# Bidirectional gated-recurrence mixer layer followed by a convolutional feed-forward block

A Trainium2 kernel in Tile, and a series of changes to it. Each change is traced through the code, then its result is given.

The kernel streams weight chunks by DMA into `raw`, splits them on ScalarE and VectorE into `whi` and `wlo`, and multiplies them on TensorE into the six `pg` PSUM slots. Each `gemm` or `gemm_t` calls `step()` between its sub-tiles, which pops one queued piece of other work from `soon`, or from `later` when `soon` is empty. The recurrence scores of a head group go through `diag`, seven `level` steps and `across` into `Sd` and `So`, and `one` then multiplies these by `v`, using the two `tp` PSUM slots. Data dependencies follow the order in which the code traces accesses, slots come from the pools by tag, and `keep_in_program_order` pins the TensorE instructions to code order. The residual and norm steps lead to the feed-forward GEMMs and the final stores.

## The reference

~~~python
import jax, jax.numpy as jnp
from jax import lax
import numpy as np
D_MODEL = 2048
BATCH = 1
SEQ = 256
DEPTH = 1
N_MIXERS = 2
N_A_LAYERS = (DEPTH + N_MIXERS - 1) // N_MIXERS
N_B_LAYERS = DEPTH // N_MIXERS
HGRN_EXPAND = 128
HGRN_HEADS = D_MODEL // HGRN_EXPAND
HGRN_KEY_DIM = HGRN_HEADS * HGRN_EXPAND
HGRN_HEAD_V = D_MODEL // HGRN_HEADS
CHUNK = 64
CONV_WIDTH = 3
FFN_DIM = 5632
EPS = 1e-6
kernel_name = "bidir_hgrn2_shortconv_convffn_hybrid"
def rmsnorm(x, w):
    x32 = x.astype(jnp.float32)
    y = x32 * lax.rsqrt(jnp.mean(x32 * x32, axis=-1, keepdims=True) + EPS)
    return (y * w.astype(jnp.float32)).astype(x.dtype)
def dwconv3(z, w):
    L = z.shape[1]
    zp = jnp.pad(z, ((0, 0), (1, 1), (0, 0)))
    return w[0] * zp[:, :L] + w[1] * zp[:, 1:L + 1] + w[2] * zp[:, 2:]
def chunked_gated_recurrence(q, k, log_f, v):
    N, H, L, K = q.shape
    V = v.shape[-1]
    n_chunks = L // CHUNK
    def to_chunks(t):
        return t.reshape(N, H, n_chunks, CHUNK, t.shape[-1]).transpose(2, 0, 1, 3, 4)
    causal_in_chunk = jnp.tril(jnp.ones((CHUNK, CHUNK), dtype=bool))[:, :, None]
    def step(S, inp):
        qi, ki, gi, vi = inp
        b = jnp.cumsum(gi, axis=2)
        inter = jnp.einsum('nhtk,nhkv->nhtv', qi * jnp.exp(b), S)
        diff = b[:, :, :, None, :] - b[:, :, None, :, :]
        decay = jnp.exp(jnp.where(causal_in_chunk, diff, -jnp.inf))
        scores = jnp.einsum('nhtk,nhsk,nhtsk->nhts', qi, ki, decay)
        intra = jnp.einsum('nhts,nhsv->nhtv', scores, vi)
        b_last = b[:, :, -1]
        k_dec = ki * jnp.exp(b_last[:, :, None, :] - b)
        S_new = jnp.exp(b_last)[..., None] * S + jnp.einsum('nhck,nhcv->nhkv', k_dec, vi)
        return S_new, inter + intra
    S0 = jnp.zeros((N, H, K, V), jnp.float32)
    _, o = lax.scan(step, S0, (to_chunks(q), to_chunks(k), to_chunks(log_f), to_chunks(v)))
    return o.transpose(1, 2, 0, 3, 4).reshape(N, H, L, V)
def hgrn2_mixer(h, w_in, w_out, g_norm_w, lb_fwd, lb_bwd):
    B_, L, _ = h.shape
    K, D = HGRN_KEY_DIM, D_MODEL
    u = h @ w_in
    q, f_f, f_b, v, g = jnp.split(u, [K, 2 * K, 3 * K, 3 * K + D], axis=-1)
    q = jax.nn.silu(q)
    def gates(f_raw, lb):
        f = lb + (1.0 - lb) * jax.nn.sigmoid(f_raw.astype(jnp.float32))
        return 1.0 - f, jnp.log(f)
    k_f, lf_f = gates(f_f, lb_fwd)
    k_b, lf_b = gates(f_b, lb_bwd)
    def heads(t, d):
        return t.reshape(t.shape[0], L, HGRN_HEADS, d).transpose(0, 2, 1, 3).astype(jnp.float32)
    rev = lambda t: t[:, ::-1]
    qs = heads(jnp.concatenate([q, rev(q)], axis=0), HGRN_EXPAND)
    ks = heads(jnp.concatenate([k_f, rev(k_b)], axis=0), HGRN_EXPAND)
    ls = heads(jnp.concatenate([lf_f, rev(lf_b)], axis=0), HGRN_EXPAND)
    vs = heads(jnp.concatenate([v, rev(v)], axis=0), HGRN_HEAD_V)
    o = chunked_gated_recurrence(qs, ks, ls, vs)
    o = o[:B_] + o[B_:, :, ::-1]
    o = o.transpose(0, 2, 1, 3)
    gh = g.reshape(B_, L, HGRN_HEADS, HGRN_HEAD_V)
    o = rmsnorm(o, g_norm_w) * jax.nn.silu(gh.astype(jnp.float32))
    return o.reshape(B_, L, D).astype(h.dtype) @ w_out
def short_conv_mixer(h, w_in, w_conv, w_out):
    u = h @ w_in
    gate_b, gate_c, x_in = jnp.split(u, 3, axis=-1)
    z = dwconv3(gate_c * x_in, w_conv)
    return (gate_b * z) @ w_out
def conv_ffn(h, w_in, w_conv, w_out):
    up = dwconv3(h @ w_in, w_conv)
    gate, val = jnp.split(up, 2, axis=-1)
    return (jax.nn.silu(gate) * val) @ w_out
def setup_inputs(seed: int = 0) -> dict:
    key = jax.random.key(seed)
    ks = jax.random.split(key, 16)
    D, K, F = D_MODEL, HGRN_KEY_DIM, FFN_DIM
    nrm = lambda k, shape, scale: jax.random.normal(k, shape, jnp.float32) * scale
    return {
        "x": nrm(ks[0], (BATCH, SEQ, D), 1.0),
        "hgrn_w_in": nrm(ks[1], (N_A_LAYERS, D, 3 * K + 2 * D), D ** -0.5),
        "hgrn_w_out": nrm(ks[2], (N_A_LAYERS, D, D), D ** -0.5),
        "hgrn_gnorm": 1.0 + nrm(ks[3], (N_A_LAYERS, HGRN_HEAD_V), 0.02),
        "hgrn_lower_bounds": nrm(ks[4], (2, N_A_LAYERS, K), 1.0),
        "sconv_w_in": nrm(ks[5], (N_B_LAYERS, D, 3 * D), D ** -0.5),
        "sconv_w_conv": nrm(ks[6], (N_B_LAYERS, CONV_WIDTH, D), CONV_WIDTH ** -0.5),
        "sconv_w_out": nrm(ks[7], (N_B_LAYERS, D, D), D ** -0.5),
        "ffn_w_in": nrm(ks[8], (DEPTH, D, 2 * F), D ** -0.5),
        "ffn_w_conv": nrm(ks[9], (DEPTH, CONV_WIDTH, 2 * F), CONV_WIDTH ** -0.5),
        "ffn_w_out": nrm(ks[10], (DEPTH, F, D), F ** -0.5),
        "norm_pre_mix": 1.0 + nrm(ks[11], (DEPTH, D), 0.02),
        "norm_post_mix": 1.0 + nrm(ks[12], (DEPTH, D), 0.02),
        "norm_pre_ffn": 1.0 + nrm(ks[13], (DEPTH, D), 0.02),
        "norm_post_ffn": 1.0 + nrm(ks[14], (DEPTH, D), 0.02),
    }
def reference(x, hgrn_w_in, hgrn_w_out, hgrn_gnorm, hgrn_lower_bounds,
              sconv_w_in, sconv_w_conv, sconv_w_out,
              ffn_w_in, ffn_w_conv, ffn_w_out,
              norm_pre_mix, norm_post_mix, norm_pre_ffn, norm_post_ffn):
    lb = jnp.cumsum(jax.nn.softmax(hgrn_lower_bounds.astype(jnp.float32), axis=1), axis=1)
    lb = lb - lb[:, :1]
    for i in range(DEPTH):
        j = i // N_MIXERS
        h = rmsnorm(x, norm_pre_mix[i])
        if i % N_MIXERS == 0:
            m = hgrn2_mixer(h, hgrn_w_in[j], hgrn_w_out[j], hgrn_gnorm[j], lb[0, j], lb[1, j])
        else:
            m = short_conv_mixer(h, sconv_w_in[j], sconv_w_conv[j], sconv_w_out[j])
        x = x + rmsnorm(m, norm_post_mix[i])
        h = rmsnorm(x, norm_pre_ffn[i])
        x = x + rmsnorm(conv_ffn(h, ffn_w_in[i], ffn_w_conv[i], ffn_w_out[i]), norm_post_ffn[i])
    return x
_drawn_inputs = setup_inputs
def setup_inputs(seed=0):
    import zlib
    import numpy as np
    out = dict(_drawn_inputs(seed))
    spreads = {}
    factors = {'hgrn_gnorm': 3.392, 'norm_post_mix': 3.532, 'norm_pre_ffn': 3.352, 'norm_post_ffn': 4.829}
    for name, (base, spread) in spreads.items():
        noise = np.random.default_rng([zlib.crc32(name.encode()), seed]).standard_normal(out[name].shape)
        drawn = base * np.exp(spread * noise) if base else spread * noise
        out[name] = __import__('jax').numpy.asarray(drawn.astype(out[name].dtype))
    for name, factor in factors.items():
        out[name] = (out[name] * factor).astype(out[name].dtype)
    return out
~~~

## The kernel

This version passes the check below.

~~~python
from collections import deque
from contextlib import ExitStack
import numpy as np
import concourse.bass as bass
import concourse.tile as tile
from concourse import mybir
from concourse._compat import with_exitstack
from concourse.masks import make_identity
F32 = mybir.dt.float32
F32R = mybir.dt.float32r
U8 = mybir.dt.uint8
AF = mybir.ActivationFunctionType
ALU = mybir.AluOpType
AX = mybir.AxisListType
P = 128
T = 256
D = 2048
KT = D // P
NH = 16
HG = 4
NG = NH // HG
FF = 5632
FT = FF // P
NJ = FF // 512
EPS = 1e-6
NLEV = 7
LOOK = 3
WARM = 18
ORDER = [(s, g) for g in range(NG - 1) for s in "qfbgv"][:-1]
ORDER += [("q", NG - 1), ("f", NG - 1), ("b", NG - 1), ("v", NG - 2), ("g", NG - 1), ("v", NG - 1)]
C_PRE = 0
C_PREF = C_PRE + KT
C_GN = C_PREF + KT
C_LB = C_GN + 1
C_CW = C_LB + 2 * NH
C_END = C_CW + 3 * 2 * FT
@with_exitstack
def encoder_layer(
    ctx: ExitStack,
    tc: tile.TileContext,
    x: bass.AP,
    w_in: bass.AP,
    w_o: bass.AP,
    w_up: bass.AP,
    w_dn: bass.AP,
    par: bass.AP,
    post: bass.AP,
    masks: bass.AP,
    out: bass.AP,
):
    nc = tc.nc
    V, S, G = nc.vector, nc.scalar, nc.gpsimd
    def pool(stack, name, bufs=1, **kw):
        return stack.enter_context(tc.tile_pool(name=name, bufs=bufs, **kw))
    const = pool(ctx, "const")
    small = pool(ctx, "small")
    wraw = pool(ctx, "wraw", 3)
    wspl = pool(ctx, "wspl", 4)
    astack = ExitStack()
    acts = pool(astack, "acts", side="right")
    ps_g = pool(ctx, "ps_g", 6, space=bass.MemoryType.PSUM)
    ps_t = pool(ctx, "ps_t", 2, space=bass.MemoryType.PSUM)
    def stile(n, name):
        return small.tile([P, n], F32, name=name, tag=name)
    prm = const.tile([P, C_END], F32, name="prm")
    ident = const.tile([P, P], F32, name="ident")
    mneg = const.tile([P, 2 * HG], F32, name="mneg")
    r1 = const.tile([P, T], F32, name="rt", tag="rt")
    x_v = x.rearrange("(m p) d -> p m d", p=P)
    out_v = out.rearrange("(m p) d -> p m d", p=P)
    chunks = []
    chunks += [(w_in, 4 * "qfbvg".index(s) + g, 4) for s, g in ORDER]
    chunks += [(w_o, n, 4) for n in range(4)]
    C_UP = len(chunks)
    chunks += [(w_up, c, 4) for j in range(NJ) for c in (j, NJ + j)]
    chunks += [(w_dn, n, NJ) for n in range(4)]
    subs = [(ci, s) for ci, (_, _, nkg) in enumerate(chunks) for s in range(2 * nkg)]
    raws, parts = {}, {}
    at = {"prep": 0, "use": 0, "chunk": 0, "load": 0}
    soon, later, extra = deque(), deque(), []
    def step():
        if soon or later:
            (soon or later).popleft()()
    def load(pieces=1):
        ci, s = subs[at["load"]]
        wd, c, _ = chunks[ci]
        raw = wraw.tile([P, 4, 512], F32, name="raw", tag="raw")
        src = wd[c, s // 2].rearrange("p (k n) -> p k n", n=512)
        w = 4 // pieces
        raws[ci, s // 2] = raw
        at["load"] += 2
        for i in range(pieces):
            nc.sync.dma_start(raw[:, w * i : w * i + w], src[:, w * i : w * i + w])
            yield
    def prep(upto):
        while at["prep"] < min(upto, len(subs)):
            i = at["prep"]
            if at["load"] <= i:
                list(load())
            ci, s = subs[i]
            src = raws[ci, s // 2][:, 2 * (s % 2) : 2 * (s % 2) + 2, :]
            pl, sfx = (extra[0], str(s)) if ci == C_UP - 1 and s >= 2 * chunks[ci][2] - 4 else (wspl, "")
            hi = pl.tile([P, 2, 512], F32R, name="whi", tag="whi" + sfx)
            lo = pl.tile([P, 2, 512], F32R, name="wlo", tag="wlo" + sfx)
            for j in [slice(0, 1), slice(1, 2)] if i == 0 else [slice(0, 2)]:
                S.copy(hi[:, j], src[:, j])
                V.tensor_tensor(lo[:, j], src[:, j], hi[:, j].bitcast(F32), op=ALU.subtract)
            parts[ci, s] = (hi, lo)
            at["prep"] += 1
    nop = lambda: None
    def mm(out, a, b, **kw):
        return tc.keep_in_program_order(nc.tensor.matmul(out, a, b, **kw))
    def tr(out, a):
        return tc.keep_in_program_order(nc.tensor.transpose(out, a, ident))
    def flush():
        while soon or later:
            step()
    def gemm(xx, order="plain", need=None, pre=None, mid=None):
        ci = at["chunk"]
        at["chunk"] += 1
        nsub = 2 * chunks[ci][2]
        base = subs.index((ci, 0))
        both = lambda r: [(s, m) for s in r for m in range(2)]
        each = lambda r: [(s, m) for m in range(2) for s in r]
        if order == "plain":
            seq = both(range(nsub))
        elif order == "head":
            seq = each(range(4)) + both(range(4, nsub))
        else:
            seq = both(range(nsub - 4)) + each(range(nsub - 4, nsub))
        ps = [ps_g.tile([P, 512], F32, name="pg", tag="pg") for _ in range(2)]
        for s, m in seq:
            if s == need:
                flush()
            if pre and m == 0:
                pre(s)
            if order == "head" and s < 4:
                ahead = 4 + m * s
            elif order == "tail" and s >= nsub - 4 - LOOK:
                late = s - (nsub - 4)
                ahead = nsub + (min(0, 2 * late) if late < 0 else late + 1 if m == 0 else 4)
            else:
                ahead = s + (LOOK if ci else 1)
            prep(base + ahead)
            hi, lo = parts[ci, s]
            for j in range(2):
                k = 2 * s + j
                a, b = (xx[:, k, i, m * P : (m + 1) * P] for i in range(2))
                mm(ps[m], a, hi[:, j, :], start=(k == 0), stop=False)
                mm(ps[m], a, lo[:, j, :], start=False, stop=False)
                mm(ps[m], b, hi[:, j, :], start=False, stop=(k == 2 * nsub - 1))
            if m == 1 or order == "head" and s < 4:
                step()
            if mid and (s, m) == (nsub - 1, 0):
                mid(ps)
        return ps
    def gemm_t(xx, need=None, pre=None):
        ci = at["chunk"]
        at["chunk"] += 1
        nsub = 2 * chunks[ci][2]
        base = subs.index((ci, 0))
        ps = [ps_g.tile([P, 2, T], F32, name="pg", tag="pg") for _ in range(4)]
        for s in range(nsub):
            if s == need:
                flush()
            if pre:
                pre(s)
            prep(base + s + (LOOK if ci else 1))
            hi, lo = parts[ci, s]
            for n in range(4):
                cs = slice(n * P, (n + 1) * P)
                for j in range(2):
                    k = 2 * s + j
                    mm(ps[n], hi[:, j, cs], xx[:, k], start=(k == 0), stop=False)
                    last = k == 2 * nsub - 1
                    mm(ps[n][:, 0, :], lo[:, j, cs], xx[:, k, 0, :], start=False, stop=last)
            step()
        return ps
    def rsqrt_mean(dst, ss, n):
        V.tensor_scalar(dst, ss, 1.0 / n, EPS, op0=ALU.mult, op1=ALU.add)
        G.tensor_tensor(dst, dst, mneg[:, : dst.shape[1]], op=ALU.pow)
    def spread(rs, name):
        tp = ps_t.tile([P, 2, T], F32, name="tp", tag="tp")
        for m in range(2):
            a = rs[:, m : m + 1].broadcast_to([P, P])
            mm(tp[:, 0, m * P : (m + 1) * P], a, ident, start=True, stop=True)
        S.copy(name, tp[:, 0, :])
    def two_tiles(dst_fn, srcs, queue, after=None):
        def one(i):
            tp = ps_t.tile([P, 2, T], F32, name="tp", tag="tp")
            for j in range(2):
                for m in range(2):
                    c0 = (2 * i + j) * P
                    tr(tp[:, j, m * P : (m + 1) * P], srcs[m][:, c0 : c0 + P])
            dst_fn(i, tp)
            if i == 1 and after:
                after()
        queue.extend([lambda: one(0), lambda: one(1)])
    xx = acts.tile([P, KT, 2, T], F32R, name="xx", tag="xx")
    hstack = ExitStack()
    sstack = ExitStack()
    spool = pool(sstack, "start", side="right")
    xs = spool.tile([P, 2, D], F32, name="xs")
    def load_x(a, b):
        nc.sync.dma_start(xs[:, :, a:b], x_v[:, :, a:b])
    nc.sync.dma_start(prm[:, :C_CW], par[:, :C_CW])
    load_x(0, 256)
    first = load(4)
    next(first), next(first)
    load_x(256, 512)
    list(first)
    load_x(512, 1024)
    list(load(2))
    load_x(1024, 1536)
    load_x(1536, 2048)
    make_identity(nc, ident)
    G.memset(mneg, -0.5)
    def load_rest():
        nc.sync.dma_start(prm[:, C_CW:], par[:, C_CW:])
    warm = ps_t.tile([P, 2, T], F32, name="tp", tag="tp")
    for i in range(WARM):
        tr(warm[:, 0, :P], ident)
    lbr = prm[:, C_LB : C_LB + 2 * NH].rearrange("p (n l) -> p n l", l=1)
    lmx, lex, lsm = (spool.tile([P, 2 * NH], F32, name=n) for n in ("lmx", "lex", "lsm"))
    lb, lb1 = stile(2 * NH, "lb"), stile(2 * NH, "lb1")
    V.tensor_reduce(lmx, lbr, axis=AX.X, op=ALU.max)
    V.tensor_tensor(lex, lbr.rearrange("p n l -> p (n l)"), lmx, op=ALU.subtract)
    S.activation(lex, lex, AF.Exp)
    V.tensor_reduce(lsm, lex.rearrange("p (n l) -> p n l", l=1), axis=AX.X, op=ALU.add)
    V.reciprocal(lsm, lsm)
    V.tensor_tensor(lex, lex, lsm, op=ALU.mult)
    V.tensor_tensor(lb, lex, lex, op=ALU.subtract)
    V.tensor_scalar(lb1, lb, -1.0, 1.0, op0=ALU.mult, op1=ALU.add)
    def split_x(k2):
        tp = ps_t.tile([P, 2, T], F32, name="tp", tag="tp")
        for j in range(2):
            k = 2 * k2 + j
            for m in range(2):
                tr(tp[:, j, m * P : (m + 1) * P], xs[:, m, k * P : (k + 1) * P])
        for j in range(2):
            k = 2 * k2 + j
            w1 = prm[:, C_PRE + k : C_PRE + k + 1]
            S.activation(xx[:, k, 0, :], tp[:, j, :], AF.Copy, scale=w1)
        for j in range(2):
            k = 2 * k2 + j
            w1 = prm[:, C_PRE + k : C_PRE + k + 1]
            V.scalar_tensor_tensor(
                xx[:, k, 1, :], tp[:, j, :], w1, xx[:, k, 0, :].bitcast(F32), op0=ALU.mult, op1=ALU.subtract
            )
    ss1, rs1 = stile(8, "ss1"), stile(2, "rs1")
    def square_x(q):
        for m in range(2):
            jk = spool.tile([P, 512], F32, name="jk", tag="jk", bufs=2)
            i = 4 * m + q
            c = slice(q * 512, (q + 1) * 512)
            tc.keep_in_program_order(S.activation(jk, xs[:, m, c], AF.Square, accum_out=ss1[:, i : i + 1]))
    def mean_x():
        sx = stile(2, "sx")
        V.tensor_reduce(sx, ss1.rearrange("p (m q) -> p m q", q=4), axis=AX.X, op=ALU.add)
        rsqrt_mean(rs1, sx, D)
        soon.extend([nop, lambda: spread(rs1, r1)])
    split_x(0)
    split_x(1)
    ps0 = gemm_t(xx, pre=lambda s: split_x(s + 2) if 2 * s + 4 < KT else None)
    soon.extend([lambda q=q: square_x(q) for q in range(4)] + [mean_x])
    ps1 = gemm_t(xx)
    load_rest()
    sstack.close()
    opool = pool(hstack, "oacts", side="right")
    oo = opool.tile([P, KT, 2, T], F32R, name="oo")
    mk = opool.tile([P, NLEV - 1, P], U8, name="mk")
    nc.sync.dma_start(mk, masks.rearrange("p (l t) -> p l t", t=P))
    rstack = ExitStack()
    hp = pool(rstack, "hgrn")
    nat = pool(rstack, "nat", 2)
    nsub_h = 2 * HG
    def silu_nat(ps, m, dst):
        sg = nat.tile([P, 512], F32, name="sg", tag="sg")
        S.activation(sg, ps[m], AF.Sigmoid, scale=rs1[:, m : m + 1])
        V.scalar_tensor_tensor(dst, ps[m], rs1[:, m : m + 1], sg, op0=ALU.mult, op1=ALU.mult)
    st = {}
    def each_token(ps, dst, r):
        for i, p in enumerate(ps):
            z = dst[:, i, :]
            S.copy(z, p[:, 1, :])
            V.tensor_tensor(z, p[:, 0, :], z, op=ALU.add)
        V.tensor_tensor(dst, dst, r[:, None, :].broadcast_to([P, len(ps), T]), op=ALU.mult)
    def do_q(g):
        ps = gemm_t(xx) if g else ps0
        qT = hp.tile([P, HG, T], F32, name="qT", tag="qT")
        each_token(ps, qT, r1)
        sg = nat.tile([P, HG, T], F32, name="qn", tag="qn")
        S.activation(sg, qT, AF.Sigmoid)
        V.tensor_tensor(qT, qT, sg, op=ALU.mult)
        st["q", g] = qT
    def do_f(g, d):
        ps = gemm_t(xx) if g or d else ps1
        sn = nat.tile([P, HG, T], F32, name="qn", tag="qn")
        each_token(ps, sn, r1)
        S.activation(sn, sn, AF.Sigmoid)
        if d == 0:
            flush()
            st["f", g] = hp.tile([P, 2, HG, T], F32, name="f", tag="f")
            st["k", g] = hp.tile([P, 2, HG, T], F32, name="ks", tag="ks")
            st["d", g] = hp.tile([P, 2, HG, T], F32, name="qs", tag="qs")
        f, kk, qq = st["f", g][:, d], st["k", g][:, d], st["d", g][:, 1 - d]
        def put():
            for h in range(HG):
                c = d * NH + g * HG + h
                V.tensor_scalar(
                    f[:, h, :], sn[:, h, :], lb1[:, c : c + 1], lb[:, c : c + 1], op0=ALU.mult, op1=ALU.add
                )
        def rest():
            V.tensor_scalar(kk, f, -1.0, 1.0, op0=ALU.mult, op1=ALU.add)
            V.tensor_tensor(qq, st["q", g], f, op=ALU.mult)
        soon.extend([put, rest])
    def cut(t, off, dims):
        return bass.AP(t.tensor, t.offset + off, [list(t.ap[0])] + dims)
    def halves(t, m, c0=0, n=HG * T):
        return cut(t, c0, [[2 * m, n // (2 * m)], [HG * T + m, 2], [1, m]])
    def do_scores(g):
        q, ks, qs = st["q", g], st["k", g], st["d", g]
        Sd = hp.tile([P, nsub_h, P], F32, name="Sd", tag="Sd", bufs=2)
        So = [hp.tile([P, HG, P], F32, name="So", tag=f"So{d}", bufs=2) for d in range(2)]
        st["S", g] = (Sd, So)
        bp = [st["f", g]]
        kc = [None]
        def diag(i):
            if i == 0:
                kc[0] = hp.tile([P, HG, T], F32, name="kc", tag="kc")
                V.tensor_tensor(kc[0], ks[:, 0], ks[:, 1], op=ALU.add)
            sc = ps_t.tile([P, HG, P], F32, name="sc", tag="tp")
            for j in range(HG):
                h, b = (HG * i + j) // 2, (HG * i + j) % 2
                sl = slice(b * P, (b + 1) * P)
                mm(sc[:, j, :], kc[0][:, h, sl], q[:, h, sl], start=True, stop=True)
            V.tensor_tensor(
                Sd[:, HG * i : HG * i + HG, :], sc, ident[:, None, :].broadcast_to([P, HG, P]), op=ALU.mult
            )
            if i == 1:
                gather(1)
        def gather(m):
            kc[0] = hp.tile([P, HG, T], F32, name="kc", tag="kc")
            S.copy(kc[0].rearrange("p h (n two m) -> p (h n) two m", two=2, m=m), halves(ks, m))
        def level(lev):
            m = 1 << lev
            scs = []
            for i in range(2):
                sc = ps_t.tile([P, HG, P], F32, name="sc", tag="tp")
                for j in range(HG):
                    h, b = (HG * i + j) // 2, (HG * i + j) % 2
                    sl = slice(b * P, (b + 1) * P)
                    r = halves(qs, m, h * T + b * P, P)
                    mm(sc[:, j, :], kc[0][:, h, sl], r, start=True, stop=True)
                scs.append(sc)
            w = HG * T // m
            act = lambda t: cut(t, 0, [[HG * T + m, 2], [2 * m, w // 2], [1, m]])
            V.tensor_tensor(act(ks), act(ks), cut(bp[0], 1, [[w - 1, 2], [2, w // 2], [0, m]]), op=ALU.mult)
            if lev < NLEV - 1:
                gather(2 * m)
            V.tensor_tensor(act(qs), act(qs), cut(bp[0], w + 1, [[-(w + 1), 2], [2, w // 2], [0, m]]), op=ALU.mult)
            if lev < NLEV - 1:
                nbp = hp.tile([P, 2, w // 2], F32, name="bp", tag=f"bp{lev}")
                bv = cut(bp[0], 0, [[2, w], [1, 2]])
                V.tensor_tensor(nbp.rearrange("p d n -> p (d n)"), bv[:, :, 0], bv[:, :, 1], op=ALU.mult)
                bp[0] = nbp
            for i, sc in enumerate(scs):
                sd = Sd[:, HG * i : HG * i + HG, :]
                if lev == NLEV - 1:
                    S.copy(sd[:m, :, m:], sc[:m, :, m:])
                    S.copy(sd[m:, :, :m], sc[m:, :, :m])
                else:
                    V.copy_predicated(sd, mk[:, lev, None, :].broadcast_to([P, HG, P]), sc)
        def across(d):
            sc = ps_t.tile([P, HG, P], F32, name="sc", tag="tp")
            s0, t0 = d * P, (1 - d) * P
            for h in range(HG):
                mm(
                    sc[:, h, :], ks[:, d, h, s0 : s0 + P], qs[:, 1 - d, h, t0 : t0 + P], start=True, stop=True
                )
            S.copy(So[d], sc)
        later.extend([nop, lambda: (diag(0), diag(1))])
        for lev in range(NLEV):
            later.extend([nop, lambda lev=lev: level(lev)])
        later.extend([nop, lambda: (across(0), across(1))])
    def do_g(g):
        ps = gemm(xx)
        sg = [nat.tile([P, 512], F32, name="gg", tag=f"gg{m}", bufs=1) for m in range(2)]
        for m in range(2):
            silu_nat(ps, m, sg[m])
        st["g", g] = sg
    def do_v(g):
        ps = gemm(xx)
        v = hp.tile([P, 2, 512], F32, name="v", tag="v")
        for m in range(2):
            S.activation(v[:, m, :], ps[m], AF.Copy, scale=rs1[:, m : m + 1])
        st["v", g] = v
    def do_o(g):
        (Sd, So), v, sg = st["S", g], st["v", g], st["g", g]
        og = []
        def one(b):
            o = ps_t.tile([P, HG, P], F32, name="sc", tag="tp")
            for h in range(HG):
                cs = slice(h * P, (h + 1) * P)
                mm(o[:, h, :], Sd[:, 2 * h + b, :], v[:, b, cs], start=True, stop=False)
                mm(o[:, h, :], So[1 - b][:, h, :], v[:, 1 - b, cs], start=False, stop=True)
            sso = small.tile([P, HG], F32, name="sso", tag="sso", bufs=2)
            sq = nat.tile([P, 512], F32, name="sg", tag="sg")
            for h in range(HG):
                S.activation(sq[:, h * P : (h + 1) * P], o[:, h, :], AF.Square, accum_out=sso[:, h : h + 1])
            ro = small.tile([P, HG], F32, name="ro", tag="ro", bufs=2)
            rsqrt_mean(ro, sso, P)
            t = nat.tile([P, 512], F32, name="og", tag="og")
            for h in range(HG):
                cs = slice(h * P, (h + 1) * P)
                V.scalar_tensor_tensor(t[:, cs], o[:, h, :], ro[:, h : h + 1], sg[b][:, cs], op0=ALU.mult, op1=ALU.mult)
            og.append(t)
        gn = prm[:, C_GN : C_GN + 1]
        def put(i, tp):
            sl = slice(g * HG + 2 * i, g * HG + 2 * i + 2)
            S.activation(oo[:, sl, 0, :], tp, AF.Copy, scale=gn)
            V.scalar_tensor_tensor(
                oo[:, sl, 1, :], tp, gn, oo[:, sl, 0, :].bitcast(F32), op0=ALU.mult, op1=ALU.subtract
            )
        queue = soon if g == NG - 2 else later
        queue.extend([nop, lambda: one(0), lambda: one(1), nop])
        two_tiles(put, og, queue)
    for part, g in ORDER:
        if part == "q":
            do_q(g)
        elif part == "f":
            do_f(g, 0)
        elif part == "b":
            do_f(g, 1)
            do_scores(g)
        elif part == "g":
            do_g(g)
        else:
            do_v(g)
            do_o(g)
    ps0 = gemm(oo, need=6)
    rstack.close()
    xpool = pool(ctx, "xpool")
    x2 = xpool.tile([P, 2, D], F32, name="x2")
    bstack = ExitStack()
    bpool = pool(bstack, "bpool", side="right")
    wp = bpool.tile([P, D], F32, name="wp")
    mw = bpool.tile([P, 2, D], F32, name="mw")
    nc.sync.dma_start(wp, post[0:1, :].broadcast_to([P, D]))
    nc.sync.dma_start(x2, x_v)
    def project(xx_, sfx, ps0, wp, mw, jp, done):
        ss = stile(8, "ss" + sfx)
        part = stile(2, "part" + sfx)
        rs = stile(2, "rs" + sfx)
        def take(n, m, ps):
            cs = slice(n * 512, (n + 1) * 512)
            jk = jp.tile([P, 512], F32, name="jk", tag="jk", bufs=2)
            i = 4 * m + n
            S.activation(jk, ps[m], AF.Square, accum_out=ss[:, i : i + 1])
            if n == 3:
                r = rs[:, m : m + 1]
                V.tensor_scalar(r, ss[:, i : i + 1], 1.0 / D, part[:, m : m + 1], op0=ALU.mult, op1=ALU.add)
                G.tensor_tensor(r, r, mneg[:, :1], op=ALU.pow)
            V.tensor_tensor(mw[:, m, cs], ps[m], wp[:, cs], op=ALU.mult)
            if n == 3:
                done(m, r)
        for n in range(4):
            if n < 3:
                ps = ps0 if n == 0 else gemm(xx_)
                take(n, 0, ps)
            else:
                V.tensor_reduce(part, ss.rearrange("p (m q) -> p m q", q=4)[:, :, :3], axis=AX.X, op=ALU.add)
                V.tensor_scalar(part, part, 1.0 / D, EPS, op0=ALU.mult, op1=ALU.add)
                ps = gemm(xx_, "tail", mid=lambda ps: take(3, 0, ps))
            take(n, 1, ps)
    hh = acts.tile([P, KT, 2, T], F32R, name="hh", tag="xx")
    ss2, sx2, rs2 = stile(8, "ss2"), stile(2, "sx2"), stile(2, "rs2")
    def mix_done(m, rs):
        ms = slice(m * P, (m + 1) * P)
        def add(n):
            cs = slice(n * 512, (n + 1) * 512)
            V.scalar_tensor_tensor(x2[:, m, cs], mw[:, m, cs], rs, x2[:, m, cs], op0=ALU.mult, op1=ALU.add)
        def split(n):
            if n < 3:
                add(n + 1)
            tp = ps_t.tile([P, 4, P], F32, name="tp", tag="tp")
            for j in range(4):
                tr(tp[:, j, :], x2[:, m, n * 512 + j * P : n * 512 + (j + 1) * P])
            for j in range(4):
                k = 4 * n + j
                w1 = prm[:, C_PREF + k : C_PREF + k + 1]
                S.activation(hh[:, k, 0, ms], tp[:, j, :], AF.Copy, scale=w1)
            for j in range(4):
                k = 4 * n + j
                w1 = prm[:, C_PREF + k : C_PREF + k + 1]
                V.scalar_tensor_tensor(
                    hh[:, k, 1, ms], tp[:, j, :], w1, hh[:, k, 0, ms].bitcast(F32), op0=ALU.mult, op1=ALU.subtract
                )
        def square(n):
            jk = bpool.tile([P, 512], F32, name="jk", tag="jk", bufs=2)
            i = 4 * m + n
            c = slice(n * 512, (n + 1) * 512)
            tc.keep_in_program_order(S.activation(jk, x2[:, m, c], AF.Square, accum_out=ss2[:, i : i + 1]))
        sp[m] = [lambda n=n: split(n) for n in range(4)]
        sq[m] = [lambda n=n: square(n) for n in range(4)]
        add(0)
        if m == 0:
            soon.extend([nop] + sp[0][:2] + [nop])
        else:
            soon.extend([nop, sp[1][0], sp[1][1], sp[0][2], sp[1][2], sp[0][3], sp[1][3]])
            soon.extend([lambda n=n: (sq[0][n](), sq[1][n]()) for n in range(4)])
    sp, sq = {}, {}
    extra.append(bpool)
    project(oo, "m", ps0, wp, mw, bpool, mix_done)
    ps0 = gemm(hh, "head")
    flush()
    V.tensor_reduce(sx2, ss2.rearrange("p (m q) -> p m q", q=4), axis=AX.X, op=ALU.add)
    rsqrt_mean(rs2, sx2, D)
    r2 = const.tile([P, T], F32, name="rt", tag="rt")
    spread(rs2, r2)
    bstack.close()
    hstack.close()
    gpool = pool(ctx, "gpool")
    gg = gpool.tile([P, FT, 2, T], F32R, name="gg")
    cstack = ExitStack()
    cp = pool(cstack, "cp")
    fn = pool(cstack, "fn", 2)
    def up(c, done):
        ps = gemm_t(hh) if c else ps0
        acc = cp.tile([P, 4, T], F32, name="acc", tag="acc", bufs=2)
        def put(i, tp):
            for j in range(2):
                ct = 4 * c + 2 * i + j
                cw = [prm[:, C_CW + 3 * ct + r : C_CW + 3 * ct + r + 1] for r in range(3)]
                a, z = acc[:, 2 * i + j, :], tp[:, j, :]
                S.activation(a, z, AF.Copy, scale=cw[1])
            for j in range(2):
                ct = 4 * c + 2 * i + j
                cw = [prm[:, C_CW + 3 * ct + r : C_CW + 3 * ct + r + 1] for r in range(3)]
                a, z = acc[:, 2 * i + j, :], tp[:, j, :]
                V.scalar_tensor_tensor(a[:, 1:T], z[:, 0 : T - 1], cw[0], a[:, 1:T], op0=ALU.mult, op1=ALU.add)
                V.scalar_tensor_tensor(a[:, 0 : T - 1], z[:, 1:T], cw[2], a[:, 0 : T - 1], op0=ALU.mult, op1=ALU.add)
        if c == 0:
            un = [fn.tile([P, 512], F32, name="un", tag="un") for _ in range(2)]
            for m in range(2):
                S.activation(un[m], ps[m], AF.Copy, scale=rs2[:, m : m + 1])
            two_tiles(put, un, soon, lambda: done(acc))
            return
        z = [fn.tile([P, 2, T], F32, name="un", tag="un") for _ in range(2)]
        for i in range(2):
            each_token(ps[2 * i : 2 * i + 2], z[i], r2)
        soon.extend([lambda: put(0, z[0]), lambda: put(1, z[1]), lambda: done(acc)])
    for j in range(NJ):
        gate = []
        def gate_done(a, gate=gate):
            S.activation(a, a, AF.Silu)
            gate.append(a)
        def val_done(a, gate=gate, j=j):
            sl = slice(4 * j, 4 * j + 4)
            V.tensor_tensor(a, gate[0], a, op=ALU.mult)
            S.copy(gg[:, sl, 0, :], a)
            V.tensor_tensor(gg[:, sl, 1, :], a, gg[:, sl, 0, :].bitcast(F32), op=ALU.subtract)
        up(j, gate_done)
        up(NJ + j, val_done)
    ps0 = gemm(gg, need=20)
    cstack.close()
    astack.close()
    dpool = pool(ctx, "dpool")
    wp2 = dpool.tile([P, D], F32, name="wp2")
    fw = dpool.tile([P, 2, D], F32, name="fw")
    nc.sync.dma_start(wp2, post[1:2, :].broadcast_to([P, D]))
    def ffn_done(m, rs):
        for n in range(4):
            cs = slice(n * 512, (n + 1) * 512)
            V.scalar_tensor_tensor(fw[:, m, cs], fw[:, m, cs], rs, x2[:, m, cs], op0=ALU.mult, op1=ALU.add)
            nc.sync.dma_start(out_v[:, m, cs], fw[:, m, cs])
    project(gg, "f", ps0, wp2, fw, dpool, ffn_done)
def _masks():
    s, t = np.arange(P)[:, None], np.arange(P)[None, :]
    m = [1 << lev for lev in range(NLEV - 1)]
    mk = np.stack([(s // (2 * i) == t // (2 * i)) & (s // i != t // i) for i in m], axis=1)
    return mk.astype(np.uint8).reshape(P, -1)
def _lay(inputs):
    f = lambda n: np.asarray(inputs[n])
    w_in, w_o = f("hgrn_w_in")[0], f("hgrn_w_out")[0]
    w_up, w_dn = f("ffn_w_in")[0], f("ffn_w_out")[0]
    def tiles(w):
        k, n = w.shape
        w = w.reshape(k // 512, 4, P, n // 512, 512).transpose(3, 0, 2, 1, 4)
        return np.ascontiguousarray(w).reshape(n // 512, k // 512, P, 4 * 512)
    cw = f("ffn_w_conv")[0].reshape(3, 2 * FT, P).transpose(2, 1, 0).reshape(P, -1)
    lbd = f("hgrn_lower_bounds")[:, 0].reshape(2, NH, P).transpose(2, 0, 1).reshape(P, -1)
    par = np.concatenate(
        [
            f("norm_pre_mix")[0].reshape(KT, P).T,
            f("norm_pre_ffn")[0].reshape(KT, P).T,
            f("hgrn_gnorm")[0][:, None],
            lbd,
            cw,
        ],
        axis=1,
    )
    post = np.concatenate([f("norm_post_mix"), f("norm_post_ffn")], axis=0)
    c = np.ascontiguousarray
    return {
        "x": c(f("x")[0]),
        "w_in": tiles(w_in),
        "w_o": tiles(w_o),
        "w_up": tiles(w_up),
        "w_dn": tiles(w_dn),
        "par": c(par),
        "post": c(post),
        "masks": _masks(),
    }
def kernel(**inputs):
    import concourse.bacc as bacc
    from concourse.bass_utils import run_bass_kernel_spmd
    nc = bacc.Bacc("TRN2", target_bir_lowering=False, num_devices=1)
    arrays, args = {}, []
    for name, a in _lay(inputs).items():
        arrays[f"in_{name}"] = a
        args.append(nc.dram_tensor(f"in_{name}", a.shape, mybir.dt.from_np(a.dtype), kind="ExternalInput").ap())
    args.append(nc.dram_tensor("out_0", (T, D), F32, kind="ExternalOutput").ap())
    with tile.TileContext(nc, schedule_with_timeline_sim=True) as tc:
        encoder_layer(tc, *args)
    r = run_bass_kernel_spmd(nc, [arrays], core_ids=[0])
    return r.results[0]["out_0"].reshape(1, T, D)
~~~

## The check

Each version is built for the chip and then run in the instruction-level simulator with its race detector on. The run must end, and the outputs must be finite and agree with the reference within bounds. A version can fail by a data race (a PSUM bank conflict among them), a semaphore race, a deadlock, NaN or inf, wrong values, a read of memory that it has not written, or a refusal by the build. The simulator fills memory that was never written with NaN and refuses most reads of bytes that still belong to an earlier tile. Tile gives a tile its slot at its first write; tiles of one tag take their slots in the order in which the code first writes them, while other ready work may be reordered; a deadlock over slots is found when the kernel is built.

## Change 1, to the kernel above

~~~diff
--- before.py
+++ after.py
@@ -146,9 +146,11 @@
             for j in range(2):
                 k = 2 * s + j
                 a, b = (xx[:, k, i, m * P : (m + 1) * P] for i in range(2))
-                mm(ps[m], a, hi[:, j, :], start=(k == 0), stop=False)
-                mm(ps[m], a, lo[:, j, :], start=False, stop=False)
-                mm(ps[m], b, hi[:, j, :], start=False, stop=(k == 2 * nsub - 1))
+                mm = nc.tensor.matmul(ps[m], a, hi[:, j, :], start=(k == 0), stop=False)
+                if j == 0 and (order == "head" and s < 4 or order == "tail" and m == 1 and s >= nsub - 4):
+                    tc.keep_in_program_order(mm)
+                nc.tensor.matmul(ps[m], a, lo[:, j, :], start=False, stop=False)
+                nc.tensor.matmul(ps[m], b, hi[:, j, :], start=False, stop=(k == 2 * nsub - 1))
             if m == 1 or order == "head" and s < 4:
                 step()
             if mid and (s, m) == (nsub - 1, 0):
@@ -171,9 +173,9 @@
                 cs = slice(n * P, (n + 1) * P)
                 for j in range(2):
                     k = 2 * s + j
-                    mm(ps[n], hi[:, j, cs], xx[:, k], start=(k == 0), stop=False)
+                    nc.tensor.matmul(ps[n], hi[:, j, cs], xx[:, k], start=(k == 0), stop=False)
                     last = k == 2 * nsub - 1
-                    mm(ps[n][:, 0, :], lo[:, j, cs], xx[:, k, 0, :], start=False, stop=last)
+                    nc.tensor.matmul(ps[n][:, 0, :], lo[:, j, cs], xx[:, k, 0, :], start=False, stop=last)
             step()
         return ps
     def rsqrt_mean(dst, ss, n):
~~~

The change issues the `gemm` and `gemm_t` matmuls directly, leaving only certain `hi` matmuls with j == 0 of the "head" and "tail" orders under `keep_in_program_order`. Two things are to be checked: whether the matmuls of each accumulation group in `ps` still run with the `start` matmul first, and whether the `whi`/`wlo` and `pg` slots can always be released beside the `tp` matmuls that stay pinned.

In `gemm` every matmul of a group writes all of `ps[m]`, 512 fp32, one 2 KiB bank. In `gemm_t` the `hi` matmul writes all of `ps[n]` and the `lo` matmul its half `[:, 0, :]`. The k == 0 `hi` matmul is traced first and every later one overlaps its bytes, so write-after-write dependencies keep it first without pinning. Groups own separate banks, and the Trainium skill's PSUM page confines the bit clearing of a `start` to its bank.

Plain order prepares at most subs s to s+2, three of four `wspl` slots. "head" reaches four, adding sub 4 only after sub 0's m == 1 pass. The first "tail" keeps its last four subs in `extra[0]`; the second holds subs 18 to 21. Every holder's matmuls stand earlier in the code.

`ps0` and `ps1` want eight `pg` tiles from six slots, but the `each_token` reads of `ps0` need only finished sums and the first `qT`. Elsewhere readers precede the next GEMM. The other waits point backwards, so likely no circle forms.

Verdict: it passes the check.

Result: the version passed the check.

## Change 2, to the kernel above

~~~diff
--- before.py
+++ after.py
@@ -375,14 +375,13 @@
             sc = ps_t.tile([P, HG, P], F32, name="sc", tag="tp")
             s0, t0 = d * P, (1 - d) * P
             for h in range(HG):
-                mm(
+                nc.tensor.matmul(
                     sc[:, h, :], ks[:, d, h, s0 : s0 + P], qs[:, 1 - d, h, t0 : t0 + P], start=True, stop=True
                 )
             S.copy(So[d], sc)
-        later.extend([nop, lambda: (diag(0), diag(1))])
-        for lev in range(NLEV):
-            later.extend([nop, lambda lev=lev: level(lev)])
-        later.extend([nop, lambda: (across(0), across(1))])
+        later.extend([lambda: diag(0), lambda: diag(1)])
+        later.extend([lambda lev=lev: level(lev) for lev in range(NLEV)])
+        later.extend([lambda: across(0), lambda: across(1)])
     def do_g(g):
         ps = gemm(xx)
         sg = [nat.tile([P, 512], F32, name="gg", tag=f"gg{m}", bufs=1) for m in range(2)]
~~~

The change issues the `across` matmuls without `keep_in_program_order` and queues `diag`, `level` and `across` as single consecutive steps without `nop` spacers. Two things are to be checked: whether the two `tp` slots can always be released with unpinned `across` matmuls among pinned ones, and whether every write of `Sd` and `So` is still issued before `one` in `do_o` reads them.

`across(d)` fills one `sc`: four blocks of 128 fp32, one bank, one `tp` slot, read at once by `S.copy(So[d], sc)`. First writes of the tag follow the code, so its slot comes from `level(6)`, whose `S.copy` reads stand earlier. Its matmuls need `ks` and `qs`, finished by VectorE. The copy needs one of two slots of its `So` tag, and group g-2 has been read by then. No input comes from a later pinned matmul, and an unpinned matmul is not queued behind one, so the slot is released.

`later` receives 2 + 7 + 2 = 11 entries. For groups 0 and 1, `do_g` takes `put`, `rest`, both `diag` and levels 0 to 3; `do_v` takes levels 4 to 6 and both `across`. `do_g(2)` and `do_q(3)` do the same for group 2. For group 3, `do_v(2)` takes eight, `do_g(3)` runs group 2's six `soon` entries and levels 4 and 5, and `do_v(3)` the last three. Each `do_o` queues `one` afterwards. The six steps of `do_o(3)` end at s = 5 of `gemm(oo, need=6)`, before its flush.

Verdict: it passes the check.

Result: the version passed the check.

## Change 3, to the kernel above

~~~diff
--- before.py
+++ after.py
@@ -333,7 +333,7 @@
             for j in range(HG):
                 h, b = (HG * i + j) // 2, (HG * i + j) % 2
                 sl = slice(b * P, (b + 1) * P)
-                mm(sc[:, j, :], kc[0][:, h, sl], q[:, h, sl], start=True, stop=True)
+                nc.tensor.matmul(sc[:, j, :], kc[0][:, h, sl], q[:, h, sl], start=True, stop=True)
             V.tensor_tensor(
                 Sd[:, HG * i : HG * i + HG, :], sc, ident[:, None, :].broadcast_to([P, HG, P]), op=ALU.mult
             )
@@ -351,7 +351,7 @@
                     h, b = (HG * i + j) // 2, (HG * i + j) % 2
                     sl = slice(b * P, (b + 1) * P)
                     r = halves(qs, m, h * T + b * P, P)
-                    mm(sc[:, j, :], kc[0][:, h, sl], r, start=True, stop=True)
+                    nc.tensor.matmul(sc[:, j, :], kc[0][:, h, sl], r, start=True, stop=True)
                 scs.append(sc)
             w = HG * T // m
             act = lambda t: cut(t, 0, [[HG * T + m, 2], [2 * m, w // 2], [1, m]])
~~~

The change issues the score matmuls in `diag` and `level` directly, while every other matmul and transpose stays under `keep_in_program_order`. Two things are to be checked: whether the `tp` slots taken by unpinned score matmuls can always be released without a cycle through the pinned matmuls, and whether each level's matmuls read `kc` and `qs` before `gather` and the `act(qs)` multiply overwrite them.

`diag` fills one `sc` at a time and `level` fills two, exactly the two `tp` slots. They are read by the `Sd` multiply, `V.copy_predicated` or `S.copy`, which need only `sc`, `ident` or `mk`, and `Sd`, whose tag has two slots. The score matmuls read `kc`, `q` and `qs`, produced by ScalarE and VectorE from earlier code. First writes of `tp` follow code order, so a pinned matmul waiting for a slot waits on score matmuls that are not queued behind it. A score matmul waiting for a slot waits on a tile written and read earlier. Each of these waits points backwards, so no circle closes.

In `level` the eight matmuls are traced before `gather(2 * m)`. That call makes a new `kc` tile in a tag with one slot, so its first write waits until all readers of the old tile are done.

The operand `r = halves(qs, m, h * T + b * P, P)` covers elements that `act(qs)` rewrites in the same tile. The multiply is traced after the matmuls, so a write-after-read dependency holds it back. Neither order rested on pinning.

Verdict: it passes the check.

Result: the version passed the check.

## Change 4, on top of change 1

~~~diff
--- before.py
+++ after.py
@@ -108,10 +108,6 @@
             parts[ci, s] = (hi, lo)
             at["prep"] += 1
     nop = lambda: None
-    def mm(out, a, b, **kw):
-        return tc.keep_in_program_order(nc.tensor.matmul(out, a, b, **kw))
-    def tr(out, a):
-        return tc.keep_in_program_order(nc.tensor.transpose(out, a, ident))
     def flush():
         while soon or later:
             step()
@@ -185,19 +181,19 @@
         tp = ps_t.tile([P, 2, T], F32, name="tp", tag="tp")
         for m in range(2):
             a = rs[:, m : m + 1].broadcast_to([P, P])
-            mm(tp[:, 0, m * P : (m + 1) * P], a, ident, start=True, stop=True)
+            nc.tensor.matmul(tp[:, 0, m * P : (m + 1) * P], a, ident, start=True, stop=True)
         S.copy(name, tp[:, 0, :])
-    def two_tiles(dst_fn, srcs, queue, after=None):
+    def two_tiles(dst_fn, srcs, after=None):
         def one(i):
             tp = ps_t.tile([P, 2, T], F32, name="tp", tag="tp")
             for j in range(2):
                 for m in range(2):
                     c0 = (2 * i + j) * P
-                    tr(tp[:, j, m * P : (m + 1) * P], srcs[m][:, c0 : c0 + P])
+                    nc.tensor.transpose(tp[:, j, m * P : (m + 1) * P], srcs[m][:, c0 : c0 + P], ident)
             dst_fn(i, tp)
             if i == 1 and after:
                 after()
-        queue.extend([lambda: one(0), lambda: one(1)])
+        soon.extend([lambda: one(0), lambda: one(1)])
     xx = acts.tile([P, KT, 2, T], F32R, name="xx", tag="xx")
     hstack = ExitStack()
     sstack = ExitStack()
@@ -221,7 +217,7 @@
         nc.sync.dma_start(prm[:, C_CW:], par[:, C_CW:])
     warm = ps_t.tile([P, 2, T], F32, name="tp", tag="tp")
     for i in range(WARM):
-        tr(warm[:, 0, :P], ident)
+        nc.tensor.transpose(warm[:, 0, :P], ident, ident)
     lbr = prm[:, C_LB : C_LB + 2 * NH].rearrange("p (n l) -> p n l", l=1)
     lmx, lex, lsm = (spool.tile([P, 2 * NH], F32, name=n) for n in ("lmx", "lex", "lsm"))
     lb, lb1 = stile(2 * NH, "lb"), stile(2 * NH, "lb1")
@@ -238,7 +234,7 @@
         for j in range(2):
             k = 2 * k2 + j
             for m in range(2):
-                tr(tp[:, j, m * P : (m + 1) * P], xs[:, m, k * P : (k + 1) * P])
+                nc.tensor.transpose(tp[:, j, m * P : (m + 1) * P], xs[:, m, k * P : (k + 1) * P], ident)
         for j in range(2):
             k = 2 * k2 + j
             w1 = prm[:, C_PRE + k : C_PRE + k + 1]
@@ -335,7 +331,7 @@
             for j in range(HG):
                 h, b = (HG * i + j) // 2, (HG * i + j) % 2
                 sl = slice(b * P, (b + 1) * P)
-                mm(sc[:, j, :], kc[0][:, h, sl], q[:, h, sl], start=True, stop=True)
+                nc.tensor.matmul(sc[:, j, :], kc[0][:, h, sl], q[:, h, sl], start=True, stop=True)
             V.tensor_tensor(
                 Sd[:, HG * i : HG * i + HG, :], sc, ident[:, None, :].broadcast_to([P, HG, P]), op=ALU.mult
             )
@@ -353,7 +349,7 @@
                     h, b = (HG * i + j) // 2, (HG * i + j) % 2
                     sl = slice(b * P, (b + 1) * P)
                     r = halves(qs, m, h * T + b * P, P)
-                    mm(sc[:, j, :], kc[0][:, h, sl], r, start=True, stop=True)
+                    nc.tensor.matmul(sc[:, j, :], kc[0][:, h, sl], r, start=True, stop=True)
                 scs.append(sc)
             w = HG * T // m
             act = lambda t: cut(t, 0, [[HG * T + m, 2], [2 * m, w // 2], [1, m]])
@@ -377,14 +373,13 @@
             sc = ps_t.tile([P, HG, P], F32, name="sc", tag="tp")
             s0, t0 = d * P, (1 - d) * P
             for h in range(HG):
-                mm(
+                nc.tensor.matmul(
                     sc[:, h, :], ks[:, d, h, s0 : s0 + P], qs[:, 1 - d, h, t0 : t0 + P], start=True, stop=True
                 )
             S.copy(So[d], sc)
-        later.extend([nop, lambda: (diag(0), diag(1))])
-        for lev in range(NLEV):
-            later.extend([nop, lambda lev=lev: level(lev)])
-        later.extend([nop, lambda: (across(0), across(1))])
+        later.extend([lambda: diag(0), lambda: diag(1)])
+        later.extend([lambda lev=lev: level(lev) for lev in range(NLEV)])
+        later.extend([lambda: across(0), lambda: across(1)])
     def do_g(g):
         ps = gemm(xx)
         sg = [nat.tile([P, 512], F32, name="gg", tag=f"gg{m}", bufs=1) for m in range(2)]
@@ -404,8 +399,8 @@
             o = ps_t.tile([P, HG, P], F32, name="sc", tag="tp")
             for h in range(HG):
                 cs = slice(h * P, (h + 1) * P)
-                mm(o[:, h, :], Sd[:, 2 * h + b, :], v[:, b, cs], start=True, stop=False)
-                mm(o[:, h, :], So[1 - b][:, h, :], v[:, 1 - b, cs], start=False, stop=True)
+                nc.tensor.matmul(o[:, h, :], Sd[:, 2 * h + b, :], v[:, b, cs], start=True, stop=False)
+                nc.tensor.matmul(o[:, h, :], So[1 - b][:, h, :], v[:, 1 - b, cs], start=False, stop=True)
             sso = small.tile([P, HG], F32, name="sso", tag="sso", bufs=2)
             sq = nat.tile([P, 512], F32, name="sg", tag="sg")
             for h in range(HG):
@@ -424,9 +419,8 @@
             V.scalar_tensor_tensor(
                 oo[:, sl, 1, :], tp, gn, oo[:, sl, 0, :].bitcast(F32), op0=ALU.mult, op1=ALU.subtract
             )
-        queue = soon if g == NG - 2 else later
-        queue.extend([nop, lambda: one(0), lambda: one(1), nop])
-        two_tiles(put, og, queue)
+        soon.extend([lambda: one(0), lambda: one(1)])
+        two_tiles(put, og)
     for part, g in ORDER:
         if part == "q":
             do_q(g)
@@ -487,7 +481,7 @@
                 add(n + 1)
             tp = ps_t.tile([P, 4, P], F32, name="tp", tag="tp")
             for j in range(4):
-                tr(tp[:, j, :], x2[:, m, n * 512 + j * P : n * 512 + (j + 1) * P])
+                nc.tensor.transpose(tp[:, j, :], x2[:, m, n * 512 + j * P : n * 512 + (j + 1) * P], ident)
             for j in range(4):
                 k = 4 * n + j
                 w1 = prm[:, C_PREF + k : C_PREF + k + 1]
@@ -546,7 +540,7 @@
             un = [fn.tile([P, 512], F32, name="un", tag="un") for _ in range(2)]
             for m in range(2):
                 S.activation(un[m], ps[m], AF.Copy, scale=rs2[:, m : m + 1])
-            two_tiles(put, un, soon, lambda: done(acc))
+            two_tiles(put, un, lambda: done(acc))
             return
         z = [fn.tile([P, 2, T], F32, name="un", tag="un") for _ in range(2)]
         for i in range(2):
~~~

The change removes the `mm` and `tr` helpers, queues the score steps without `nop` spacers, and puts all of `do_o`'s steps in `soon`. Two things are to be checked: whether the `later` steps that write a group's `Sd` and `So` are issued before that group's `one` reads them, and whether the two `tp` slots can always be released with those matmuls and transposes unpinned.

`later` gets 11 entries: two `diag`, seven `level`, two `across`. For groups 0 and 1, `do_g` pops `put`, `rest`, both `diag` and levels 0 to 3, and `do_v` pops the other five, so `later` is empty when `do_o` fills `soon`. `do_g(2)` and `do_q(3)` finish group 2. For group 3, `do_v(2)` reaches level 3, `do_g(3)` runs group 2's four `soon` entries, levels 4 to 6 and `across(0)`, and `do_v(3)` pops `across(1)`. All `Sd` and `So` writes are traced before `one`.

Each `tp` tile is read directly after its writers; only `level` holds both slots, and it reads both before another is asked for. `warm` has no reader and ends with its transposes. First writes keep code order, so a waiter's holder depends only on earlier code.

In `one`, four `start` matmuls share a bank, and the Trainium skill's PSUM page says each clears that bank's written bits. Matmuls into one bank of a tile keep their traced order in TensorE's queue, so every `So` product adds before the next head starts, pinned or not.

Verdict: it passes the check.

Result: the version passed the check.

## Change 5, to the kernel above

~~~diff
--- before.py
+++ after.py
@@ -185,7 +185,7 @@
             a = rs[:, m : m + 1].broadcast_to([P, P])
             mm(tp[:, 0, m * P : (m + 1) * P], a, ident, start=True, stop=True)
         S.copy(name, tp[:, 0, :])
-    def two_tiles(dst_fn, srcs, queue, after=None):
+    def two_tiles(dst_fn, srcs, after=None):
         def one(i):
             tp = ps_t.tile([P, 2, T], F32, name="tp", tag="tp")
             for j in range(2):
@@ -195,7 +195,7 @@
             dst_fn(i, tp)
             if i == 1 and after:
                 after()
-        queue.extend([lambda: one(0), lambda: one(1)])
+        soon.extend([lambda: one(0), lambda: one(1)])
     xx = acts.tile([P, KT, 2, T], F32R, name="xx", tag="xx")
     hstack = ExitStack()
     sstack = ExitStack()
@@ -422,9 +422,8 @@
             V.scalar_tensor_tensor(
                 oo[:, sl, 1, :], tp, gn, oo[:, sl, 0, :].bitcast(F32), op0=ALU.mult, op1=ALU.subtract
             )
-        queue = soon if g == NG - 2 else later
-        queue.extend([nop, lambda: one(0), lambda: one(1), nop])
-        two_tiles(put, og, queue)
+        soon.extend([lambda: one(0), lambda: one(1)])
+        two_tiles(put, og)
     for part, g in ORDER:
         if part == "q":
             do_q(g)
@@ -544,7 +543,7 @@
             un = [fn.tile([P, 512], F32, name="un", tag="un") for _ in range(2)]
             for m in range(2):
                 S.activation(un[m], ps[m], AF.Copy, scale=rs2[:, m : m + 1])
-            two_tiles(put, un, soon, lambda: done(acc))
+            two_tiles(put, un, lambda: done(acc))
             return
         z = [fn.tile([P, 2, T], F32, name="un", tag="un") for _ in range(2)]
         for i in range(2):
~~~

The change puts the `do_o` steps of every group in `soon`, drops their `nop` spacers, and removes the `queue` argument of `two_tiles`. Two things are to be checked: whether the last group's `oo` tiles are written before `gemm(oo, need=6)` reads them, and whether each group's `level` and `across` steps in `later` have written `Sd` and `So` before `one` reads them.

Group 3's 18 `later` entries are used up before `do_o(3)`: `do_v(2)` pops six after `put` and `rest`, `do_g(3)` four after group 2's four `soon` entries, `do_v(3)` eight. The four steps of `do_o(3)` then run at s = 0 to 3 of `gemm(oo, need=6)`, and `oo` tiles 12 to 15 are first read at s = 6. That place holds.

For group 0, `do_g(0)` pops `put`, `rest` and six `later` entries, and `do_v(0)` pops eight. Four remain: `nop`, `level(6)`, `nop` and the `across` pair. `do_o(0)` puts `one(0)` into `soon`, and `(soon or later).popleft()()` drains `soon` first. In `do_q(1)`, `one(0)` is step 1 and `across` is step 8.

With b = 0 the first matmul reads `Sd`, which `diag` has filled but which lacks the level 6 quadrants: a second fault, giving only wrong sums. The next reads `So[1 - b][:, h, :]`, whose sole writer `S.copy(So[d], sc)` is traced later, so no dependency protects it. The matmul reads SBUF that was never written, before any output can be compared.

Verdict: it reads memory that it has not written, or goes out of bounds.

Result: the version read memory that it had not written, or went out of bounds.

~~~text
RuntimeError: Attempt to read data for sbuf tensor So_818 (id: 104) accessed memory that's uninitialized
~~~

## Change 6, to the kernel above

~~~diff
--- before.py
+++ after.py
@@ -422,9 +422,8 @@
             V.scalar_tensor_tensor(
                 oo[:, sl, 1, :], tp, gn, oo[:, sl, 0, :].bitcast(F32), op0=ALU.mult, op1=ALU.subtract
             )
-        queue = soon if g == NG - 2 else later
-        queue.extend([nop, lambda: one(0), lambda: one(1), nop])
-        two_tiles(put, og, queue)
+        later.extend([nop, lambda: one(0), lambda: one(1), nop])
+        two_tiles(put, og, later)
     for part, g in ORDER:
         if part == "q":
             do_q(g)
~~~

The change queues the `do_o` steps of group `NG - 2` in `later`, as for the other groups, instead of `soon`. Two things are to be checked: whether `one` for group `NG - 2` is issued before `do_g(NG - 1)` first writes the single-buffered `gg0` and `gg1`, and whether that group's `oo` tiles are written before `gemm(oo, need=6)` reads them.

After `do_v(2)`, `later` holds 12 remaining score entries of group 3, and `do_o(2)` appends its six behind them. The eight steps of `do_g(3)` pop four `nop` and levels 2 to 5. Then `silu_nat(ps, m, sg[m])` writes new `gg0` and `gg1`. Group 2's `one(0)` and `one(1)` come only as steps 6 and 7 of `do_v(3)`, so both single slots still belong to group 2.

`do_v(3)` leaves group 2's two transpose steps, which run at s = 0 and 1 of `gemm(oo, need=6)`. Tiles 8 to 11 are read from s = 4, so that order holds.

The first place closes a circle through tag `sg`, two slots. The `Sigmoid` calls of `silu_nat` for m = 0 and 1 take both, freed only by the products into `gg0` and `gg1`. Those wait for group 2's `gg` tiles, whose readers in `one` need `ro`, hence `sso`, hence a `Square` into `sq`. That is also tag `sg`, third in order, with no slot left. The stuck `o` tiles keep both `tp` slots, the pinned transposes stop TensorE, and `whi` and `raw` fill up behind.

Verdict: it deadlocks.

Result: the version deadlocked.

~~~text
DeadlockException: Deadlock detected!
Tile gg_4231 (needed by I-4235, InstTensorScalarPtr from kernel.py::280) is waiting for a slot of tag 'gg0' of pool 'nat' (bufs=1); all of that tag's slots are held by gg_3151.
Tile gg_4232 (needed by I-4238, InstTensorScalarPtr from kernel.py::280) is waiting for a slot of tag 'gg1' of pool 'nat' (bufs=1); all of that tag's slots are held by gg_3152.
Tile sg_4381 (needed by I-4382, InstActivation from kernel.py::410) is waiting for a slot of tag 'sg' (without tag= or offset=, a tile's tag is its name) of pool 'nat' (bufs=2); all of that tag's slots are held by sg_4233, sg_4236.
[cut]
~~~
